# A change to a kernel

A Trainium2 kernel in Tile. Each change is traced through the code before it is run; then its result is given, and at the end why.

## The inputs

From the reference program:

~~~python
D_MODEL = 1024
BATCH = 1
SEQ = 512
DEPTH = 2
MIX_WIDTH = D_MODEL // 2
N_BRANCH = 3
A_HEAD_DIM = 64
A_HEADS = MIX_WIDTH // A_HEAD_DIM
A_WIDTH = A_HEADS * A_HEAD_DIM
A_RANK_W = 64
A_RANK_A = 64
A_RANK_G = 128
A_GN_EPS = 64e-5
B_KEY_DIM = 128
B_VAL_DIM = 128
B_HEADS = MIX_WIDTH // B_VAL_DIM
B_WIDTH = B_HEADS * B_VAL_DIM
B_CHUNK = 64
C_HEAD_DIM = 64
C_HEADS = MIX_WIDTH // C_HEAD_DIM
C_KV_HEADS = 2
C_WIDTH = C_HEADS * C_HEAD_DIM
IDX_HEADS = 4
IDX_DIM = C_HEAD_DIM
TOPK_MAX = 256
Q_BLOCK = 128
ROPE_THETA = 10000.0
D_FF = 2816
CONV_WIDTH = 3
NORM_EPS = 1e-6
A_COLS = 3 * A_WIDTH + A_RANK_W + A_RANK_A + A_RANK_G
B_COLS = 4 * B_WIDTH
C_COLS = C_WIDTH + 2 * C_KV_HEADS * C_HEAD_DIM + IDX_HEADS * IDX_DIM + IDX_DIM + IDX_HEADS
GATE_COLS = N_BRANCH * D_MODEL
IN_COLS = A_COLS + B_COLS + C_COLS + GATE_COLS
kernel_name = 'hybrid_rwkv7_hgrn2_dsa_block'
F32 = jnp.float32
_drawn_inputs = setup_inputs
def setup_inputs(seed: int = 0) -> dict:
    key = jax.random.key(seed)
    ks = iter(jax.random.split(key, 32))
    def nrm(shape, scale):
        return jax.random.normal(next(ks), shape, F32) * scale
    def uni(shape, lo, hi):
        return jax.random.uniform(next(ks), shape, F32, lo, hi)
    f2 = 2 * D_FF
    return {
        'x': nrm((BATCH, SEQ, D_MODEL), 1.0),
        'norm_mix_g': 1.0 + nrm((DEPTH, D_MODEL), 0.02),
        'w_in': nrm((DEPTH, D_MODEL, IN_COLS), D_MODEL ** -0.5),
        'a_mu': uni((DEPTH, A_COLS), 0.0, 1.0),
        'a_w0': uni((DEPTH, A_WIDTH), -5.0, 0.0),
        'a_w_up': nrm((DEPTH, A_RANK_W, A_WIDTH), 0.5 * A_RANK_W ** -0.5),
        'a_a0': nrm((DEPTH, A_WIDTH), 0.5),
        'a_a_up': nrm((DEPTH, A_RANK_A, A_WIDTH), 0.5 * A_RANK_A ** -0.5),
        'a_g_up': nrm((DEPTH, A_RANK_G, A_WIDTH), A_RANK_G ** -0.5),
        'a_k_k': 0.85 + nrm((DEPTH, A_WIDTH), 0.05),
        'a_k_a': 1.0 + nrm((DEPTH, A_WIDTH), 0.05),
        'a_r_k': nrm((DEPTH, A_HEADS, A_HEAD_DIM), 0.1),
        'a_gn_g': 1.0 + nrm((DEPTH, A_WIDTH), 0.02),
        'a_gn_b': nrm((DEPTH, A_WIDTH), 0.02),
        'b_lb_logits': nrm((DEPTH, B_HEADS * B_KEY_DIM), 1.0),
        'b_gn_g': 1.0 + nrm((DEPTH, B_WIDTH), 0.02),
        'w_branch': nrm((DEPTH, N_BRANCH, MIX_WIDTH, D_MODEL), MIX_WIDTH ** -0.5),
        'w_o': nrm((DEPTH, D_MODEL, D_MODEL), D_MODEL ** -0.5),
        'norm_ffn_g': 1.0 + nrm((DEPTH, D_MODEL), 0.02),
        'w_up': nrm((DEPTH, D_MODEL, f2), D_MODEL ** -0.5),
        'conv_w': nrm((DEPTH, CONV_WIDTH, f2), CONV_WIDTH ** -0.5),
        'conv_b': nrm((DEPTH, f2), 0.02),
        'w_down': nrm((DEPTH, D_FF, D_MODEL), D_FF ** -0.5),
        'norm_final_g': 1.0 + nrm((D_MODEL,), 0.02),
    }
def setup_inputs(seed=0):
    import zlib
    import numpy as np
    out = dict(_drawn_inputs(seed))
    spreads = {}
    factors = {'a_w_up': 3.794,
     'a_k_k': 3.387,
     'a_gn_g': 5.715,
     'a_gn_b': 5.148,
     'b_gn_g': 5.258,
     'norm_final_g': 8.461,
     'norm_ffn_g': 5.02,
     'conv_b': 4.824}
    for name, (base, spread) in spreads.items():
        noise = np.random.default_rng([zlib.crc32(name.encode()), seed]).standard_normal(out[name].shape)
        drawn = base * np.exp(spread * noise) if base else spread * noise
        out[name] = __import__('jax').numpy.asarray(drawn.astype(out[name].dtype))
    for name, factor in factors.items():
        out[name] = (out[name] * factor).astype(out[name].dtype)
    return out
~~~

## The kernel

This version passes the check below. Parts that the changes do not touch are left out, as marked.

~~~python
import math
from contextlib import ExitStack, contextmanager
import numpy as np
import concourse.bass as bass
import concourse.tile as tile
from concourse import mybir
from concourse._compat import with_exitstack
F32 = mybir.dt.float32
F32R = mybir.dt.float32r
I32 = mybir.dt.int32
AF = mybir.ActivationFunctionType
ALU = mybir.AluOpType
PSUM = bass.MemoryType.PSUM
P = 128
D = 1024
T = 512
KT = D // P
DEPTH = 2
MW = 512
D_FF = 2816
NF = D_FF // P
A0, B0, C0, G0 = 0, 1792, 3840, 4932
NORM_EPS = 1e-6
A_GN_EPS = 64e-5
CH = 64
NCH = T // CH
NEG = -1e30
FILL = -3e38
SENT = -3.3e38
TOPK = 128
NT, NRAW, NHL, NRT = 46, 3, 5, 3
class Meter:
    def __init__(self, engine):
        self.engine, self.t, self.slack = engine, 0.0, 0.0
    def matmul(self, out, lhsT, rhs, **kw):
        m, n = (math.prod(a.shape[1:]) for a in (lhsT, rhs))
        if rhs.dtype == F32R:
            cost = max(n, 256) / 2400
        else:
            cost = max(n / 600, 0.2 if m > 64 else 0.025)
        self.t += cost
        self.slack += cost * max(0.0, 1.0 - lhsT.shape[0] * m / 8192)
        return self.engine.matmul(out, lhsT, rhs, **kw)
    def transpose(self, *args, **kw):
        self.t += 0.11
        return self.engine.transpose(*args, **kw)
# ... lines 47 to 50 left out
    def step(gen):
        t0, s0 = meter.t, meter.slack
        try:
            wait = next(gen)
        except StopIteration:
            wait = None
        return meter.t - t0, meter.slack - s0, wait
# ... lines 58 to 93 left out
BURST = 0.3
def shape_constants():
    p = np.arange(P)
    cols, parts = {}, []
    def add(name, a):
        a = np.ascontiguousarray(a, np.float32).reshape(P, -1)
        cols[name] = (sum(x.shape[1] for x in parts), a.shape[1])
        parts.append(a)
# ... lines 102 to 123 left out
    rope = np.stack([cos[p % 32], np.where(p[:, None] % 64 < 32, -1.0, 1.0) * sin[p % 32]])
    return np.concatenate(parts, 1), cols, np.ascontiguousarray(rope, np.float32)
CONST, CCOL, ROPE = shape_constants()
CHEAD = CCOL["headsum"][0]
VEC, CONV = {}, 4 * 2 * NF
def _vec_cols():
    at = 0
    for name, n in (("norm_mix_g", 8), ("a_mu", 14), ("a_w0", 4), ("a_a0", 4), ("a_k_k", 4), ("a_k_a", 4),
                    ("a_r_k", 4), ("a_gn_g", 4), ("a_gn_b", 4), ("lb0", 4), ("lb1", 4), ("b_gn_g", 4),
                    ("norm_ffn_g", 8), ("norm_final_g", 8)):
        VEC[name] = (at, n)
        at += n
    return at
NVEC = _vec_cols()
def lay_vectors(g):
    cols = []
    for lay in range(DEPTH):
        rows = {"lb0": g["b_lb_logits"][0], "lb1": g["b_lb_logits"][lay], "norm_final_g": g["norm_final_g"]}
        for name in VEC:
            v = rows[name] if name in rows else g[name][lay]
            cols.append(v.reshape(-1, P).T)
        for j in range(3):
            cols.append(g["conv_w"][lay, j].reshape(-1, P).T)
        cols.append(g["conv_b"][lay].reshape(-1, P).T)
    return np.ascontiguousarray(np.concatenate(cols, 1))
@with_exitstack
def tile_hybrid_trunk(ctx: ExitStack, tc: tile.TileContext, x, vectors, w_in, a_w_up, a_a_up, a_g_up, w_branch, w_o,
# ... lines 151 to 153 left out
    cp = ctx.enter_context(tc.tile_pool(name="cp", bufs=1))
    hp = ctx.enter_context(tc.tile_pool(name="hp", bufs=1))
    wp = ctx.enter_context(tc.tile_pool(name="wp", bufs=2))
    mm = ctx.enter_context(tc.tile_pool(name="mm", bufs=2, space=PSUM))
    lx = [ctx.enter_context(tc.tile_pool(name=f"lx{i}", bufs=3, space=PSUM)) for i in range(2)]
# ... lines 159 to 161 left out
    def prio(kind):
        at[now[-1]] = tc.cur_priority
        now.append(kind)
        tc.cur_priority = at[kind]
        try:
            yield
        finally:
            at[now.pop()] = tc.cur_priority
            tc.cur_priority = at[now[-1]]
    def bank():
        return mm.tile([P, T], F32, name="acc")
    def lane_bank(i):
        return lambda: lx[i].tile([P, T], F32, name=f"lane{i}")
    mbank = lane_bank(0)
    headsel = None
    def tap(name, ap, lo=None):
        if taps and name in taps:
            nc.sync.dma_start(taps[name], ap)
    cst = cp.tile([P, CONST.shape[1]], F32, name="cst")
    vct = cp.tile([P, vectors.shape[1]], F32, name="vct")
    act.dma_start(vct, vectors)
    act.dma_start(cst[:, :CHEAD], consts[:, :CHEAD])
    def cc(name):
        o, n = CCOL[name]
        return cst[:, o:o + n]
# ... lines 187 to 189 left out
    mk = cp.tile([P, 5, 32], I32, name="upmask")
    def row_tiles(tag, dt=F32):
        return [hp.tile([P, T], dt, name=f"{tag}{k}") for k in range(KT)]
# ... lines 193 to 196 left out
    pbd = [cp.tile([P, 4, P], F32, name=f"pbd{i}") for i in range(2)]
    for t_ in pbd:
        pool.memset(t_, 0.0)
    def rsqrt(y, t, x):
        dve.tensor_scalar(y.bitcast(I32), x.bitcast(I32), 1, None, op0=ALU.logical_shift_right)
        dve.tensor_scalar(y.bitcast(I32), y.bitcast(I32), -1, 0x5f3759df, op0=ALU.mult, op1=ALU.add)
        for _ in range(3):
            dve.tensor_mul(t, y, y)
            dve.scalar_tensor_tensor(t, t, -0.5, x, op0=ALU.mult, op1=ALU.mult)
            dve.scalar_tensor_tensor(y, t, 1.5, y, op0=ALU.add, op1=ALU.mult)
    def group_sums(ps, sq, sel, n):
        for w in range(4):
            pe.matmul(ps[:, n * w:n * w + n], sq[:, w * P:(w + 1) * P], sel, start=True, stop=True)
    def spread(ps, y, n):
        m = P // n
        for w in range(4):
            for i in range(n):
                pe.matmul(ps[m * i:m * i + m, w * P:(w + 1) * P], y[:, n * w + i:n * w + i + 1].to_broadcast([P, m]),
                          ident, start=True, stop=True)
    def split(hi, lo, src, eng=None):
        act.copy(hi, src)
        (eng or pool).tensor_sub(lo, src, hi.bitcast(F32))
    ahead = []
    def wload(src):
        if ahead:
            return ahead.pop(0)
        kk, n = src.shape[0] // P, src.shape[1]
        per = max(512 // n, 1)
        parts = []
        with prio("feed"):
            raw = wp.tile([P, 1024], F32, name="wraw", bufs=NRAW)
            vr = raw[:, :kk * n].rearrange("p (k n) -> p k n", n=n)
            nc.sync.dma_start(vr, src.rearrange("(k p) n -> p k n", p=P))
            for k0 in range(0, kk, per):
                k1 = min(k0 + per, kk)
                hi = wp.tile([P, 512], F32R, name="whi", bufs=NHL)
                lo = wp.tile([P, 512], F32R, name="wlo", bufs=NHL)
                vh, vl = (t_[:, :(k1 - k0) * n].rearrange("p (k n) -> p k n", n=n) for t_ in (hi, lo))
                split(vh, vl, vr[:, k0:k1])
                parts += [(vh[:, k], vl[:, k]) for k in range(k1 - k0)]
        return parts
    def big(ps, src, xh, xl, k0=0, first=True, last=True, c0=0, w=None):
        w = w or wload(src)
        n = ps.shape[0]
        for k, (wh, wl) in enumerate(w):
            pe.matmul(ps, wh[:, c0:c0 + n], xh[k0 + k], start=first and k == 0, stop=False)
            pe.matmul(ps, wh[:, c0:c0 + n], xl[k0 + k], start=False, stop=False)
            pe.matmul(ps, wl[:, c0:c0 + n], xh[k0 + k], start=False, stop=last and k == len(w) - 1)
            yield 0.0
    vecs = []
    for lay in range(depth):
        o = lay * (NVEC + CONV)
        vecs.append((vct[:, o:o + NVEC], vct[:, o + NVEC:o + NVEC + CONV].rearrange("p (a b) -> p a b", a=4),
                     cp.tile([P, 64], F32, name=f"vex{lay}")))
    def col(lay, name, i=0):
        o, _ = VEC[name]
        return vecs[lay][0][:, o + i:o + i + 1]
    EX = {}
# ... lines 255 to 257 left out
    def ex(lay, name, i=0):
        o, _ = EX[name]
        return vecs[lay][2][:, o + i:o + i + 1]
    def derive(lay):
        v, _, e = vecs[lay]
        def vv(name):
            o, n = VEC[name]
            return v[:, o:o + n]
        def ee(name):
            o, n = EX[name]
            return e[:, o:o + n]
# ... lines 269 to 274 left out
        if lay > 0:
            d = cp.tile([P, 12], F32, name=f"lbt{lay}")
# ... lines 277 to 284 left out
    for lay in range(depth):
        derive(lay)
    class Norm:
        def __init__(self, pool_, lay, name, hh=None, hl=None):
            self.pool, self.lay, self.name, self.hh, self.hl = pool_, lay, name, hh, hl
            self.acc = pool_.tile([P, T], F32, name="nacc", bufs=1)
        def take(self, k):
            g = col(self.lay, self.name, k)
            act.activation(self.hh[k], h[k], AF.Copy, scale=g)
            dve.scalar_tensor_tensor(self.hl[k], h[k], g, self.hh[k].bitcast(F32), op0=ALU.mult, op1=ALU.subtract)
            self.square(k)
        def square(self, k):
            if k == 0:
                act.activation(self.acc, h[k], AF.Square)
            else:
                sq = self.pool.tile([P, T], F32, name="nsq", bufs=2)
                act.activation(sq, h[k], AF.Square)
                dve.tensor_add(self.acc, self.acc, sq)
        def rows(self):
            rb = cp.tile([P, T], F32, name="nrb")
            ss = mbank()
            group_sums(ss, self.acc, ones[:, 0:1], 1)
            st = self.pool.tile([P, 12], F32, name="nst", bufs=1)
            ms, tt, y1 = (st[:, 4 * i:4 * i + 4] for i in range(3))
            dve.tensor_scalar(ms, ss[:, 0:4], 1.0 / D, NORM_EPS, op0=ALU.mult, op1=ALU.add)
            rsqrt(y1, tt, ms)
            ps = mbank()
            spread(ps, y1, 1)
            dve.tensor_copy(rb, ps)
            self.rb = rb
        def scaled(self, k, u):
            dve.scalar_tensor_tensor(u, h[k], col(self.lay, self.name, k), self.rb, op0=ALU.mult, op1=ALU.mult)
    feed = dict(left=0, src=None, rb=None, tmp=None, then=None, side=None, bank=None)
    def late_bank():
        n = [0]
        def take():
            n[0] += 1
            return bank() if n[0] < 3 else lane_bank(1)()
        return take
    def gates(lay, n, dst):
        g0 = G0 + n * D
        for d in range(KT):
            ps = bank()
            yield from big(ps, w_in[lay, :, g0 + d * P:g0 + d * P + P], uh, ul)
            t_ = rp.tile([P, T], F32, name="rt", bufs=NRT)
            with prio("feed"):
                act.activation(t_, ps, AF.Tanh, scale=0.5)
            act.dma_start(dst[d], t_)
    def merge(lay, n, ys, th, mg, done=None):
# ... lines 334 to 337 left out
        for half in range(4):
            w = wload(w_branch[lay, n, :, half * 256:(half + 1) * 256])
            for j in range(2):
                d = half * 2 + j
                t_ = mg[d] if n == 2 else rp.tile([P, T], F32, name="rt", bufs=NRT)
# ... lines 343 to 352 left out
                with prio("feed"):
# ... lines 354 to 356 left out
                    if done:
                        done(d)
    def project(src, use):
        nonlocal uh, ul
        late = feed["left"] > 0
        ps = feed["bank"]() if late else bank()
        n = src.shape[1]
        ps = ps if n == P else ps[:n]
        if late:
            yield from big(ps, src, *feed["src"])
            feed["left"] -= 1
        else:
            yield from big(ps, src, uh, ul)
        with prio("feed"):
            if late:
                t_ = feed["tmp"]()
                dve.tensor_mul(t_, ps, feed["rb"])
                ps = t_
            r = use(ps)
        if late:
            feed["side"](feed["left"])
            if feed["left"] == 0:
                uh, ul = feed["then"]()
        return r
    def project_c(lay, st):
        hs = row_tiles("h", F32R)
        st.update(q=hs, kh=[t2(f"kh{i}", F32R) for i in range(2)], kl=[t2(f"kl{i}", F32R) for i in range(2)],
                  qi=[t2(f"ci{i}") for i in range(2)], kid=t2("cki"), vn=t2("cvn"),
                  win=mp.tile([P, 4, 4], F32, name="win"))
        cos, sin = t2("cos"), t2("sin")
        act.dma_start(cos, rope_cs[0])
        act.dma_start(sin, rope_cs[1])
        kid, win = st["kid"], st["win"]
        every, lo_, hi_ = slice(0, P), slice(0, 64), slice(64, P)
        c0 = C0
        def rope(ps, n, outs):
            ts = rp.tile([P, T], F32, name="rt", bufs=NRT)
            act.copy(ts[:n], ps[:n])
            tw = rp.tile([P, T], F32, name="rt", bufs=NRT)
            for b in range(n // 32):
                act.dma_start(tw[32 * (b ^ 1):32 * (b ^ 1) + 32], ts[32 * b:32 * b + 32])
            a = rp.tile([P, T], F32, name="ra")
            pool.tensor_mul(a[:n], ts[:n], cos[:n])
            dve.tensor_mul(tw[:n], tw[:n], sin[:n])
            for dst, r in outs:
                dve.tensor_add(dst, a[r], tw[r])
        def keys(ps):
            kd = [t2("kd") for _ in range(2)]
            rope(ps, P, [(kd[0][0:64], lo_), (kd[0][64:P], lo_), (kd[1][0:64], hi_), (kd[1][64:P], hi_)])
            for i in range(2):
                split(st["kh"][i], st["kl"][i], kd[i])
        def queries(j):
            def use(ps):
                qf = t2("qf")
                rope(ps, P, [(qf, every)])
                a, b = st["q"][2 * j], st["q"][2 * j + 1]
                act.copy(a[lo_], qf[lo_])
                pool.tensor_sub(a[hi_], qf[lo_], a[lo_].bitcast(F32))
                act.copy(b[hi_], qf[hi_])
                pool.tensor_sub(b[lo_], qf[hi_], b[hi_].bitcast(F32))
            return use
        def index_keys(ps):
            act.activation(wis[64:68], ps[64:68], AF.Copy, scale=0.0625)
            rope(ps, 64, [(kid[0:64], lo_), (kid[64:P], lo_)])
        wis, vt = t2("wis"), t2("vt")
        def cols(o, n=P):
            return w_in[lay, :, c0 + o:c0 + o + n]
        for j in range(2):
            yield from project(cols(768 + P * j), lambda ps: rope(ps, P, [(st["qi"][j], every)]))
        yield from project(cols(1024, 68), index_keys)
        yield from project(cols(640), lambda ps: act.copy(vt, ps))
        pw = bank()
        for tb in range(4):
            pe.transpose(pw[:, 4 * tb:4 * tb + 4], wis[64:68, tb * P:(tb + 1) * P], ident[64:68, 64:68])
        with prio("feed"):
            dve.tensor_copy(win, pw[:, 0:16].rearrange("p (b c) -> p b c", b=4))
        yield 0.0
        yield from project(cols(512), keys)
        pv = bank()
        for tb in range(4):
            pe.transpose(pv[:, tb * P:(tb + 1) * P], vt[:, tb * P:(tb + 1) * P], ident)
        with prio("feed"):
            dve.tensor_copy(st["vn"], pv)
        yield 0.0
        for j in range(4):
            yield from project(cols(P * j), queries(j))
    def select(st, tb, cbank):
        qi, kid, win = st["qi"], st["kid"], st["win"]
        S = P * (tb + 1)
        sc = t2("sc")
        for ih in range(4):
            b = 64 * (ih % 2)
            ps = cbank()
            pe.matmul(ps[:, :S], qi[ih // 2][b:b + 64, tb * P:(tb + 1) * P], kid[b:b + 64, :S], start=True, stop=True)
            rl = t2("rl")
            act.activation(rl[:, :S], ps[:, :S], AF.Relu)
            wc = win[:, tb, ih:ih + 1]
            if ih == 0:
                dve.tensor_scalar_mul(sc[:, :S], rl[:, :S], wc)
            else:
                dve.scalar_tensor_tensor(sc[:, :S], rl[:, :S], wc, sc[:, :S], op0=ALU.mult, op1=ALU.add)
            yield 0.8
        dve.tensor_add(sc[:, S - P:S], sc[:, S - P:S], cc("causal_fill"))
        m8 = mp.tile([P, 8], F32, name="m8")
        for _ in range(TOPK // 8):
            dve.max(m8, sc[:, :S])
            dve.match_replace(sc[:, :S], m8, sc[:, :S], SENT)
            yield S * 2.1e-3 + 0.3
        dve.tensor_scalar(sc[:, :S], sc[:, :S], SENT, NEG, op0=ALU.not_equal, op1=ALU.mult)
        st["bias", tb] = sc
    def attend(st, tb, lbank, y):
        q, kh, kl = st["q"], st["kh"], st["kl"]
        vn = st["vn"].rearrange("p (b c) -> p b c", b=4)
        if tb == 0:
            y.update({i: t2(f"yc{i}") for i in range(4)})
        bias = st["bias", tb] if tb else cc("causal_neg")
        S = P * (tb + 1)
        c_ = slice(tb * P, (tb + 1) * P)
        for kv in range(2):
            pr = [t2("pr") for g in range(4)]
            for g in range(4):
                hd = 4 * kv + g
# ... lines 479 to 482 left out
                st_ = mp.tile([P, 4], F32, name="cst", bufs=4)
# ... lines 484 to 493 left out
            def values(sb):
                for par in range(2):
                    pe.matmul(yp[64 * par:64 * par + 64, :256], vn[:, sb, kv * 64:kv * 64 + 64],
                              pts[sb][:, par * 256:par * 256 + 256], start=(sb == 0), stop=(sb == tb))
            for sb in range(tb + 1):
                pt = lbank()
                for g in range(4):
                    pe.transpose(pt[:, ((g % 2) * 2 + g // 2) * P:((g % 2) * 2 + g // 2 + 1) * P],
                                 pr[g][:, sb * P:(sb + 1) * P], ident)
                pts.append(t2("pts"))
                act.copy(pts[sb], pt)
                yield 0.4
                if sb:
                    values(sb - 1)
                    yield 0.3
            yield 0.6
            values(tb)
            for i in range(2):
                act.copy(y[2 * kv + i][:, c_], yp[:, i * P:(i + 1) * P])
        if tb == 3:
            tap("yc", y[0])
        yield 0.5
    DC = -math.exp(-0.5)
    def shift_mix(lay, mt, dst):
        def use(ps):
            act.activation(dst, ps, AF.Copy, scale=ex(lay, "omu", mt))
            dve.scalar_tensor_tensor(dst[:, 1:], ps[:, :T - 1], col(lay, "a_mu", mt), dst[:, 1:], op0=ALU.mult,
                                     op1=ALU.add)
        return use
    def common_a(lay, st):
        wa, gd = t2("wa"), t2("gd")
        for j, dst in enumerate((wa, gd)):
            yield from project(w_in[lay, :, A0 + 1536 + P * j:A0 + 1664 + P * j], shift_mix(lay, 12 + j, dst))
        act.activation(wa[0:64], wa[0:64], AF.Tanh)
        act.activation(gd, gd, AF.Tanh, scale=0.5)
        dve.tensor_scalar(gd, gd, 0.5, 0.5, op0=ALU.mult, op1=ALU.add)
        st["com"] = (wa, gd)
    def project_a(lay, pr, st):
        ts = []
        for i, nm in enumerate("rkv"):
            c0 = A0 + 512 * i + P * pr
            ts.append(t2(f"a{nm}"))
            yield from project(w_in[lay, :, c0:c0 + P], shift_mix(lay, 4 * i + pr, ts[-1]))
        st["rkv", pr] = ts
    def pair_a(lay, pr, st, lane, mbank, y):
        s2 = t2
        cbank = mbank
        r, k, v = st["rkv", pr]
        wa, gd = st["com"]
        c_ = slice(pr * P, (pr + 1) * P)
        wup = mp.tile([P, 2, P], F32, name="wug", bufs=2)
        with prio("feed"):
            act.dma_start(wup[0:64, 0], a_w_up[lay, :, c_])
            act.dma_start(wup[64:P, 0], a_a_up[lay, :, c_])
            act.dma_start(wup[:, 1], a_g_up[lay, :, c_])
        def ch(t):
            return t.rearrange("p (c t) -> p c t", t=CH)
        zw = mbank()
        pe.matmul(zw, wup[0:64, 0], wa[0:64], start=True, stop=True)
        ld = s2("ld")
        act.activation(ld, zw, AF.Tanh, bias=ex(lay, "w0h", pr), scale=0.5)
        dve.tensor_scalar(ld, ld, 0.5 * DC, 0.5 * DC, op0=ALU.mult, op1=ALU.add)
        cum = s2("cum")
        reset = s2("reset")
        pool.memset(reset, 1.0)
        pool.memset(ch(reset)[:, :, 0:1], 0.0)
        dve.tensor_tensor_scan(cum, reset, ld, 0.0, ALU.mult, ALU.add)
        za = mbank()
        pe.matmul(za, wup[64:P, 0], wa[64:P], start=True, stop=True)
        th = s2("ath")
        act.activation(th, za, AF.Tanh, bias=ex(lay, "a0h", pr), scale=0.5)
        gam = mp.tile([P, NCH, CH + 1], F32, name=f"gam{lane}")
        pool.memset(gam[:, :, 0:1], 1.0)
        act.activation(gam[:, :, 1:], ch(cum), AF.Exp)
        ig = s2("ig")
        act.activation(ig, cum, AF.Exp, scale=-1.0)
        yield 0.7
        sq = s2("asq")
        act.activation(sq, k, AF.Square, scale=col(lay, "a_k_k", pr))
        ks = mbank()
        group_sums(ks, sq, headsel, 2)
        rs = mp.tile([P, 24], F32, name=f"ars{lane}")
# ... lines 576 to 579 left out
        spread(kb, rs[:, 8:16], 2)
        kkn = s2("kkn")
        dve.scalar_tensor_tensor(kkn, k, col(lay, "a_k_k", pr), kb, op0=ALU.mult, op1=ALU.mult)
        km = s2("km")
        dve.tensor_scalar(km, th, ex(lay, "kah", pr), ex(lay, "okah", pr), op0=ALU.mult, op1=ALU.add)
        dve.tensor_mul(km, km, k)
        dve.tensor_scalar(th, th, 0.5, 0.5, op0=ALU.mult, op1=ALU.add)
        yield 3.0
        AR = [s2("AR").rearrange("p (c a t) -> p c a t", a=2, t=CH) for _ in range(2)]
        BK = [s2("BK").rearrange("p (c a t) -> p c a t", a=2, t=CH) for _ in range(2)]
# ... lines 590 to 600 left out
        def AR_(rows, c):
            return AR[c // 4][rows, c % 4]
        def BK_(rows, c):
            return BK[c // 4][rows, c % 4]
        def pack(name, n):
            p_ = s2(name).rearrange("p (n c t) -> p n c t", n=2, t=32)
            return [p_[:, i] for i in range(n)]
        (N, U), (Tt, X) = pack("NU", 2), pack("TX", 2)
        L21 = mp.tile([P, NCH, 32], F32, name=f"L21{lane}")
        def half_bank():
            return mbank()[:, :P].rearrange("p (c t) -> p c t", t=32)
        def bc(name):
            return cc(name).unsqueeze(1).to_broadcast([P, 4, 32])
        def quad(fn, n):
            for c in range(4):
                for q in range(4):
                    fn(c, q, slice(32 * q, 32 * q + 32))
                if c % 2:
                    yield n if c == 3 else 0.0
        def sub(q):
            return slice(64 * (q // 2), 64 * (q // 2) + 64), slice(32 * (q % 2), 32 * (q % 2) + 32)
# ... lines 622 to 624 left out
            def f(c, q, o):
                rows, sb = sub(q)
                pe.matmul(pn[o, c], BK[g][rows, c, 0, sb], AR[g][rows, c, 0, sb], start=True, stop=True,
                          tile_position=(rows.start, o.start))
# ... lines 629 to 645 left out
        VV = [s2("VV").rearrange("p (c d) -> p c d", c=4) for _ in range(2)]
        BKn = [s2("BKn").rearrange("p (c d) -> p c d", c=4) for _ in range(2)]
        for g in range(2):
            pv = cbank()
            for c in range(4):
                pe.matmul(pv[64:P, c * P:(c + 1) * P], v[:, (4 * g + c) * CH:(4 * g + c + 1) * CH], cc("center"),
                          start=True, stop=True)
            act.copy(VV[g][64:P], pv[64:P].rearrange("p (c d) -> p c d", c=4))
            pb = cbank()
            for c in range(4):
                pe.transpose(pb[:, c * P:(c + 1) * P], BK[g][:, c].rearrange("p a t -> p (a t)"), ident)
            act.copy(BKn[g], pb.rearrange("p (c d) -> p c d", c=4))
            yield 0.2
        Gs = [[s2("Gs").rearrange("p (c d) -> p c d", c=4) for _ in range(2)] for _ in range(2)]
        gmask = cc("gmask").unsqueeze(1).to_broadcast([P, 4, P])
        for hd in range(2):
            rows = slice(64 * hd, 64 * hd + 64)
            for g in range(2):
                pg = cbank()
                for c in range(4):
                    pe.matmul(pg[:, c * P:(c + 1) * P], BK[g][rows, c].rearrange("p a t -> p (a t)"),
                              AR[g][rows, c].rearrange("p a t -> p (a t)"), start=True, stop=True)
                dve.tensor_mul(Gs[hd][g], pg.rearrange("p (c d) -> p c d", c=4), gmask)
                yield 0.2
        bv = s2("bv")
        dve.scalar_tensor_tensor(bv, r, col(lay, "a_r_k", pr), km, op0=ALU.mult, op1=ALU.mult)
        def late_parts():
            bs = cbank()
            pe.matmul(bs, cc("headsum"), bv, start=True, stop=True)
            dve.tensor_mul(bv, bs, v)
            yield
            pk = cbank()
            for c in range(NCH):
                for hd in range(2):
                    rows = slice(64 * hd, 64 * hd + 64)
                    pe.matmul(pk[rows, c * CH:(c + 1) * CH], Gs[hd][c // 4][64:P, c % 4, 0:64],
                              VV[c // 4][64:P, c % 4, rows], start=True, stop=True)
            act.copy(LV, ch(pk))
            yield
        LV = s2("LV").rearrange("p (c t) -> p c t", t=CH)
        parts = late_parts()
        for m in (2, 4, 8, 16):
            for g in range(2):
                cg = slice(4 * g, 4 * g + 4)
                px = half_bank()
                yield from quad(lambda c, q, o: pe.matmul(px[o, c], N[o, 4 * g + c], Tt[o, 4 * g + c], start=True,
                                                          stop=True, tile_position=(o.start, o.start)), 0.3 * g)
                dve.tensor_mul(X[:, cg], px, bc(f"low{m}"))
            for g in range(2):
                cg = slice(4 * g, 4 * g + 4)
                pt = half_bank()
                yield from quad(lambda c, q, o: pe.matmul(pt[o, c], U[o, 4 * g + c], X[o, 4 * g + c], start=True,
                                                          stop=True, tile_position=(o.start, o.start)), 0.6 * g)
                dve.tensor_add(Tt[:, cg], Tt[:, cg], pt)
# ... lines 700 to 724 left out
        SS = s2("SS").rearrange("p (c t) -> p c t", t=CH)
        for c in range(NCH):
# ... lines 727 to 730 left out
            else:
# ... lines 732 to 735 left out
                p1s = mp.tile([P, CH], F32, name=f"p1s{lane}")
# ... lines 737 to 747 left out
            if c < NCH - 1:
# ... lines 749 to 755 left out
                else:
                    Sg = mp.tile([P, CH], F32, name=f"Sg{lane}")
# ... lines 758 to 760 left out
        Y = [mbank()[:, :256].rearrange("p (b d) -> p b d", d=64) for _ in range(2)]
        for c in range(NCH):
            o = slice(64 * (c % 2), 64 * (c % 2) + 64)
            for hd in range(2):
                rows = slice(64 * hd, 64 * hd + 64)
                if c > 0:
                    pe.matmul(Y[hd][o, c // 2], AR_(rows, c)[:, 1], SS[rows, c], start=True, stop=False)
                pe.matmul(Y[hd][o, c // 2], Gs[hd][c // 4][:, c % 4, 64:P], VV[c // 4][:, c % 4, rows], start=c == 0,
                          stop=True)
            if c % 2:
                yield 0.0 if c < 7 else 4.5
        rs = mp.tile([P, 24], F32, name=f"ars{lane}")
        sq = s2("asq").rearrange("p (h b d) -> p h b d", h=2, d=64)
        yn = s2("yn").rearrange("p (b d) -> p b d", d=P)
        for hd in range(2):
            act.activation(sq[:, hd], Y[hd], AF.Square)
# ... lines 777 to 783 left out
        for b in range(4):
            pe.transpose(yp[:, b * P:(b + 1) * P], yn[:, b], ident)
        yt = s2("yt")
        dve.tensor_scalar(yt, yp, col(lay, "a_gn_g", pr), col(lay, "a_gn_b", pr), op0=ALU.mult, op1=ALU.add)
        pool.tensor_add(yt, yt, bv)
        gps = mbank()
        pe.matmul(gps, wup[:, 1], gd, start=True, stop=True)
        dve.tensor_mul(yt, yt, gps)
        act.dma_start(y[pr], yt)
        tap(f"ya{pr}", yt)
        yield 0.5
    def project_b(lay, hd, st):
        def cols(i):
            return w_in[lay, :, B0 + 512 * i + P * hd:B0 + 512 * i + P * hd + P]
        q, g, vi = t2("bq"), t2("bg"), t2("bvi")
        F, k = t2("bF"), t2("bk")
        def silu(ps):
            act.activation(g, ps, AF.Tanh, scale=0.5)
            dve.scalar_tensor_tensor(g, g, 1.0, ps, op0=ALU.add, op1=ALU.mult)
        def values(ps):
            act.copy(vt, ps)
        vt = t2("vt")
        yield from project(cols(2), values)
        yield from project(cols(1), lambda ps: gate_b(lay, hd, ps, F, k))
        yield from project(cols(0), lambda ps: act.copy(q, ps))
        pv = bank()
        for tb in range(4):
            pe.transpose(pv[:, tb * P:(tb + 1) * P], vt[:, tb * P:(tb + 1) * P], ident)
        with prio("feed"):
            dve.tensor_copy(vi, pv)
        yield 0.0
        yield from project(cols(3), silu)
        st["b", hd] = (q, F, k, g, vi.rearrange("p (b c) -> p b c", b=4))
    def gate_b(lay, hd, ps, F, k):
        sp = rp.tile([P, T], F32, name="ra")
# ... lines 819 to 821 left out
        dve.scalar_tensor_tensor(F, ps, 0.0, sp, op0=ALU.min, op1=ALU.subtract)
        dve.scalar_tensor_tensor(k, ps, 0.0, sp, op0=ALU.max, op1=ALU.add)
# ... lines 824 to 832 left out
    def head_b(lay, hd, st, lane, mbank, y):
        q, F, k, g, vi = st["b", hd]
        s2, cbank = t2, mbank
        pb = pbd[lane]
        def acc32(lhs, rhs):
            ps = mbank()
            for w in range(16):
                o = slice(32 * (w % 4), 32 * (w % 4) + 32)
                pe.matmul(ps[o, 32 * (w // 4):32 * (w // 4) + 32], lhs[:, 32 * w:32 * w + 32],
                          rhs[:, 32 * w:32 * w + 32], start=True, stop=True, tile_position=(0, o.start))
            return ps[:, :P].rearrange("p (w t) -> p w t", t=32)
        d32 = mp.tile([P, 4, 32], F32, name=f"d32{lane}")
        dve.tensor_mul(d32, acc32(k, q), cc("eye32").unsqueeze(1).to_broadcast([P, 4, 32]))
        off1 = off2 = None
        for lv in range(9):
            m = 1 << lv
            nb = T // (2 * m)
            def lu(t):
                tv = t.rearrange("p (b u m) -> p b u m", u=2, m=m)
                return tv[:, :, 0], tv[:, :, 1]
# ... lines 853 to 856 left out
            X, E = s2("bX"), s2("bE")
# ... lines 858 to 904 left out
        ops = cbank()
        def pv(w, sb, scores, first=False, last=False):
            pe.matmul(ops[:, w * P:(w + 1) * P], scores, vi[:, sb], start=first, stop=last)
        for w in range(4):
# ... lines 909 to 916 left out
        rs = mp.tile([P, 12], F32, name=f"brs{lane}")
# ... lines 918 to 932 left out
    def ffn_up(lay, fw, hh, hl, hidden):
        cw = vecs[lay][1]
        def conv(ps, j):
            c = fw.tile([P, T], F32, name="fc", bufs=6)
            act.activation(c, ps, AF.Identity, bias=cw[:, 3, j:j + 1], scale=cw[:, 2, j:j + 1])
            dve.scalar_tensor_tensor(c[:, 1:], ps[:, :T - 1], cw[:, 1, j:j + 1], c[:, 1:], op0=ALU.mult, op1=ALU.add)
            dve.scalar_tensor_tensor(c[:, 2:], ps[:, :T - 2], cw[:, 0, j:j + 1], c[:, 2:], op0=ALU.mult, op1=ALU.add)
            return c
        for jb in range(NF):
            cg = drain(project(w_up[lay, :, jb * P:jb * P + P], lambda ps: conv(ps, jb)))
            act.activation(cg, cg, AF.Silu)
            o = D_FF + jb * P
            cv = drain(project(w_up[lay, :, o:o + P], lambda ps: conv(ps, NF + jb)))
            dve.tensor_mul(cv, cv, cg)
            hh[jb], hl[jb] = hidden(jb)
            split(hh[jb], hl[jb], cv)
    def ffn_down(lay, hh, hl, done):
        for d in range(KT):
            ps = bank()
            for k0, k1 in ((0, 8), (8, 16), (16, NF)):
                drain(big(ps, w_down[lay, k0 * P:k1 * P, d * P:d * P + P], hh, hl, k0=k0, first=k0 == 0,
                          last=k1 == NF))
            dve.tensor_add(h[d], h[d], ps)
            done(d)
    headsel = cc("headsum").rearrange("p (h d) -> p h d", h=2)[:, :, 0]
    def drain(gen):
        while True:
            try:
                next(gen)
            except StopIteration as e:
                return e.value
    def tapped(name):
        if taps and lay == 0 and name in taps:
            for k in range(KT):
                nc.sync.dma_start(taps[name][:, k], h[k])
    uh, ul = row_tiles("uh", F32R), row_tiles("ul", F32R)
    with tc.tile_pool(name="n0", bufs=1) as n0:
# ... lines 970 to 973 left out
            nrm = Norm(n0, 0, "norm_mix_g", uh, ul)
            for k in range(KT):
                nrm.take(k)
            nrm.rows()
            ahead += [first, wload(w_in[0, :, A0 + 1536 + P:A0 + 1536 + 2 * P])]
            nc.sync.dma_start(cst[:, CHEAD:], consts[:, CHEAD:])
        for i, m in enumerate((1, 2, 4, 8, 16)):
            dve.tensor_copy(mk[:, i], cc(f"up{m}"))
            upmask[m] = mk[:, i]
    for lay in range(depth):
        with ExitStack() as ls:
            mp = ls.enter_context(tc.tile_pool(name="mp", bufs=1))
            rp = ls.enter_context(tc.tile_pool(name="rp", bufs=1))
            def t2(name, dt=F32):
                return mp.tile([P, T], dt, name=name, tag="t", bufs=NT)
            for k in range(KT):
                act.dma_start(hold[k], h[k])
            us = [t2("us") for _ in range(KT)]
            def side(left, us=us):
                for k in {4: range(0, 2), 3: range(2, 4), 2: range(4, 6), 1: range(6, 8)}.get(left, ()):
                    nrm.scaled(k, us[k])
            def resplit(us=us):
                a, b = row_tiles("uh", F32R), row_tiles("ul", F32R)
                for k in range(KT):
                    split(a[k], b[k], us[k], dve)
                return a, b
            feed.update(left=5, src=(uh, ul), rb=nrm.rb, tmp=lambda: t2("late"), then=resplit, side=side,
                        bank=late_bank())
            st, ys = {}, {0: y_out[0], 1: y_out[1], 2: {}}
            mg = []
            def pair_tiles():
                return [t2(f"yh{i}", F32R) for i in range(4)], [t2(f"yl{i}", F32R) for i in range(4)]
            def ysplit(n):
                def make():
                    yh, yl = pair_tiles()
                    for i in range(4):
                        y = ys[n][i]
                        if n < 2:
                            y = t2("yr")
                            act.dma_start(y, ys[n][i])
                        split(yh[i], yl[i], y)
                    return yh, yl
                return make
            def halve(k):
                if k == 0:
                    st["m"] = row_tiles("uh", F32R), row_tiles("ul", F32R)
                mh, ml = (t_[k] for t_ in st["m"])
                act.activation(mh, mg[k], AF.Copy, scale=0.5)
                dve.scalar_tensor_tensor(ml, mg[k], 0.5, mh.bitcast(F32), op0=ALU.mult, op1=ALU.subtract)
# ... lines 1023 to 1043 left out
        with ExitStack() as fs:
            fb = fs.enter_context(tc.tile_pool(name="fb", bufs=1))
            fw = fs.enter_context(tc.tile_pool(name="fw", bufs=2))
            def hidden(j):
                return fb.tile([P, T], F32R, name=f"hh{j}"), fb.tile([P, T], F32R, name=f"hl{j}")
# ... lines 1049 to 1062 left out
            def side(left):
                for k in {3: range(0, 2), 2: range(2, 5), 1: range(5, 8)}.get(left, ()):
                    u = fw.tile([P, T], F32, name="fu", bufs=2)
                    nrm.scaled(k, u)
                    split(uh[k], ul[k], u)
            feed.update(left=4, src=(gh, gl), rb=nrm.rb, tmp=lambda: fw.tile([P, T], F32, name="fc", bufs=6),
# ... lines 1069 to 1081 left out
    with tc.tile_pool(name="op", bufs=1) as op:
        for k in range(KT):
            u = op.tile([P, T], F32, name=f"o{k}")
            nrm.scaled(k, u)
            (nc.sync if k % 2 else act).dma_start(out[k], u)
_INS = ["x", "vectors", "w_in", "a_w_up", "a_a_up", "a_g_up", "w_branch", "w_o", "w_up", "w_down", "consts", "rope"]
def layouts(inputs):
    g = {name: np.asarray(a) for name, a in inputs.items()}
    g["x"] = np.ascontiguousarray(g["x"][0].T).reshape(KT, P, T)
    g["vectors"] = lay_vectors(g)
    g["consts"], g["rope"] = CONST, ROPE
    return {name: np.ascontiguousarray(g[name]) for name in _INS}
def kernel(**inputs):
# ... lines 1095 to 1098 left out
    for name, a in layouts(inputs).items():
        arrays[f"in_{name}_dram"] = a
        args.append(nc.dram_tensor(f"in_{name}_dram", a.shape, mybir.dt.from_np(a.dtype), kind="ExternalInput").ap())
    args.append(nc.dram_tensor("out_dram", (KT, P, T), F32, kind="ExternalOutput").ap())
# ... lines 1103 to 1107 left out
~~~

## The check

Each version is built for the chip and then run in the instruction-level simulator with its race detector on. The run must end, and the outputs must be finite and agree with the reference within bounds. A version can fail by a data race, a semaphore race, a deadlock, NaN or inf, wrong values, a read of memory that it has not written, or a refusal by the build. The simulator fills memory that was never written with NaN and refuses most reads of bytes that still belong to an earlier tile. Tile gives a tile its slot at its first write; tiles of one tag take their slots in the order in which the code first writes them, while other ready work may be reordered; a deadlock over slots is found when the kernel is built.

## Change 1, to the kernel above

~~~diff
--- before.py
+++ after.py
@@ -28,7 +28,7 @@
 FILL = -3e38
 SENT = -3.3e38
 TOPK = 128
-NT, NRAW, NHL, NRT = 46, 3, 5, 3
+NT, NRAW, NHL, NRT = 46, 2, 5, 3
 class Meter:
     def __init__(self, engine):
         self.engine, self.t, self.slack = engine, 0.0, 0.0
@@ -381,12 +381,12 @@
     def project_c(lay, st):
         hs = row_tiles("h", F32R)
         st.update(q=hs, kh=[t2(f"kh{i}", F32R) for i in range(2)], kl=[t2(f"kl{i}", F32R) for i in range(2)],
-                  qi=[t2(f"ci{i}") for i in range(2)], kid=t2("cki"), vn=t2("cvn"),
+                  qi=[t2(f"ci{i}", F32R) for i in range(4)], kih=t2("kih", F32R), kil=t2("kil", F32R), vn=t2("cvn"),
                   win=mp.tile([P, 4, 4], F32, name="win"))
         cos, sin = t2("cos"), t2("sin")
         act.dma_start(cos, rope_cs[0])
         act.dma_start(sin, rope_cs[1])
-        kid, win = st["kid"], st["win"]
+        win = st["win"]
         every, lo_, hi_ = slice(0, P), slice(0, 64), slice(64, P)
         c0 = C0
         def rope(ps, n, outs):
@@ -405,11 +405,11 @@
             rope(ps, P, [(kd[0][0:64], lo_), (kd[0][64:P], lo_), (kd[1][0:64], hi_), (kd[1][64:P], hi_)])
             for i in range(2):
                 split(st["kh"][i], st["kl"][i], kd[i])
-        def queries(j):
+        def queries(dst, j):
             def use(ps):
                 qf = t2("qf")
                 rope(ps, P, [(qf, every)])
-                a, b = st["q"][2 * j], st["q"][2 * j + 1]
+                a, b = st[dst][2 * j], st[dst][2 * j + 1]
                 act.copy(a[lo_], qf[lo_])
                 pool.tensor_sub(a[hi_], qf[lo_], a[lo_].bitcast(F32))
                 act.copy(b[hi_], qf[hi_])
@@ -417,12 +417,14 @@
             return use
         def index_keys(ps):
             act.activation(wis[64:68], ps[64:68], AF.Copy, scale=0.0625)
+            kid = t2("cki")
             rope(ps, 64, [(kid[0:64], lo_), (kid[64:P], lo_)])
+            split(st["kih"], st["kil"], kid)
         wis, vt = t2("wis"), t2("vt")
         def cols(o, n=P):
             return w_in[lay, :, c0 + o:c0 + o + n]
         for j in range(2):
-            yield from project(cols(768 + P * j), lambda ps: rope(ps, P, [(st["qi"][j], every)]))
+            yield from project(cols(768 + P * j), queries("qi", j))
         yield from project(cols(1024, 68), index_keys)
         yield from project(cols(640), lambda ps: act.copy(vt, ps))
         pw = bank()
@@ -439,15 +441,17 @@
             dve.tensor_copy(st["vn"], pv)
         yield 0.0
         for j in range(4):
-            yield from project(cols(P * j), queries(j))
+            yield from project(cols(P * j), queries("q", j))
     def select(st, tb, cbank):
-        qi, kid, win = st["qi"], st["kid"], st["win"]
+        qi, kih, kil, win = st["qi"], st["kih"], st["kil"], st["win"]
+        c_ = slice(tb * P, (tb + 1) * P)
         S = P * (tb + 1)
         sc = t2("sc")
         for ih in range(4):
             b = 64 * (ih % 2)
             ps = cbank()
-            pe.matmul(ps[:, :S], qi[ih // 2][b:b + 64, tb * P:(tb + 1) * P], kid[b:b + 64, :S], start=True, stop=True)
+            pe.matmul(ps[:, :S], qi[ih][:, c_], kih[:, :S], start=True, stop=False)
+            pe.matmul(ps[:, :S], qi[ih][b:b + 64, c_], kil[b:b + 64, :S], start=False, stop=True)
             rl = t2("rl")
             act.activation(rl[:, :S], ps[:, :S], AF.Relu)
             wc = win[:, tb, ih:ih + 1]
@@ -522,12 +526,18 @@
         return use
     def common_a(lay, st):
         wa, gd = t2("wa"), t2("gd")
+        ws, as_, gh, gl = (t2(n, F32R) for n in ("ws", "as", "gh", "gl"))
         for j, dst in enumerate((wa, gd)):
             yield from project(w_in[lay, :, A0 + 1536 + P * j:A0 + 1664 + P * j], shift_mix(lay, 12 + j, dst))
         act.activation(wa[0:64], wa[0:64], AF.Tanh)
         act.activation(gd, gd, AF.Tanh, scale=0.5)
         dve.tensor_scalar(gd, gd, 0.5, 0.5, op0=ALU.mult, op1=ALU.add)
-        st["com"] = (wa, gd)
+        split(gh, gl, gd)
+        act.copy(ws[0:64], wa[0:64])
+        pool.tensor_sub(ws[64:P], wa[0:64], ws[0:64].bitcast(F32))
+        act.copy(as_[64:P], wa[64:P])
+        pool.tensor_sub(as_[0:64], wa[64:P], as_[64:P].bitcast(F32))
+        st["com"] = (ws, as_, gh, gl)
     def project_a(lay, pr, st):
         ts = []
         for i, nm in enumerate("rkv"):
@@ -539,17 +549,21 @@
         s2 = t2
         cbank = mbank
         r, k, v = st["rkv", pr]
-        wa, gd = st["com"]
+        ws, as_, gh, gl = st["com"]
         c_ = slice(pr * P, (pr + 1) * P)
-        wup = mp.tile([P, 2, P], F32, name="wug", bufs=2)
+        wup = mp.tile([P, 3, P], F32, name="wug")
+        wuh, wul = mp.tile([P, 3, P], F32R, name="wuh", bufs=2), mp.tile([P, 3, P], F32R, name="wul", bufs=2)
         with prio("feed"):
-            act.dma_start(wup[0:64, 0], a_w_up[lay, :, c_])
-            act.dma_start(wup[64:P, 0], a_a_up[lay, :, c_])
-            act.dma_start(wup[:, 1], a_g_up[lay, :, c_])
+            for i, w in enumerate((a_w_up, a_a_up)):
+                act.dma_start(wup[0:64, i], w[lay, :, c_])
+                act.dma_start(wup[64:P, i], w[lay, :, c_])
+            act.dma_start(wup[:, 2], a_g_up[lay, :, c_])
+            split(wuh, wul, wup)
         def ch(t):
             return t.rearrange("p (c t) -> p c t", t=CH)
         zw = mbank()
-        pe.matmul(zw, wup[0:64, 0], wa[0:64], start=True, stop=True)
+        pe.matmul(zw, wuh[:, 0], ws, start=True, stop=False)
+        pe.matmul(zw, wul[0:64, 0], ws[0:64], start=False, stop=True)
         ld = s2("ld")
         act.activation(ld, zw, AF.Tanh, bias=ex(lay, "w0h", pr), scale=0.5)
         dve.tensor_scalar(ld, ld, 0.5 * DC, 0.5 * DC, op0=ALU.mult, op1=ALU.add)
@@ -559,7 +573,8 @@
         pool.memset(ch(reset)[:, :, 0:1], 0.0)
         dve.tensor_tensor_scan(cum, reset, ld, 0.0, ALU.mult, ALU.add)
         za = mbank()
-        pe.matmul(za, wup[64:P, 0], wa[64:P], start=True, stop=True)
+        pe.matmul(za, wuh[:, 1], as_, start=True, stop=False)
+        pe.matmul(za, wul[64:P, 1], as_[64:P], start=False, stop=True)
         th = s2("ath")
         act.activation(th, za, AF.Tanh, bias=ex(lay, "a0h", pr), scale=0.5)
         gam = mp.tile([P, NCH, CH + 1], F32, name=f"gam{lane}")
@@ -669,9 +684,12 @@
                 yield 0.2
         bv = s2("bv")
         dve.scalar_tensor_tensor(bv, r, col(lay, "a_r_k", pr), km, op0=ALU.mult, op1=ALU.mult)
+        bvh, bvl = s2("bvh", F32R), s2("bvl", F32R)
+        split(bvh, bvl, bv)
         def late_parts():
             bs = cbank()
-            pe.matmul(bs, cc("headsum"), bv, start=True, stop=True)
+            pe.matmul(bs, headsum, bvh, start=True, stop=False)
+            pe.matmul(bs, headsum, bvl, start=False, stop=True)
             dve.tensor_mul(bv, bs, v)
             yield
             pk = cbank()
@@ -787,7 +805,9 @@
         dve.tensor_scalar(yt, yp, col(lay, "a_gn_g", pr), col(lay, "a_gn_b", pr), op0=ALU.mult, op1=ALU.add)
         pool.tensor_add(yt, yt, bv)
         gps = mbank()
-        pe.matmul(gps, wup[:, 1], gd, start=True, stop=True)
+        pe.matmul(gps, wuh[:, 2], gh, start=True, stop=False)
+        pe.matmul(gps, wuh[:, 2], gl, start=False, stop=False)
+        pe.matmul(gps, wul[:, 2], gh, start=False, stop=True)
         dve.tensor_mul(yt, yt, gps)
         act.dma_start(y[pr], yt)
         tap(f"ya{pr}", yt)
@@ -954,6 +974,8 @@
                           last=k1 == NF))
             dve.tensor_add(h[d], h[d], ps)
             done(d)
+    headsum = cp.tile([P, P], F32R, name="hsum")
+    act.copy(headsum, cc("headsum"))
     headsel = cc("headsum").rearrange("p (h d) -> p h d", h=2)[:, :, 0]
     def drain(gen):
         while True:
~~~

### Trace

1. The diff, in order.
   - `NRAW` 3 to 2: tag "wraw" has two slots.
   - `project_c`: `qi` becomes four F32R tiles; `kih`, `kil` replace the stored `kid`. All are in tag "t".
   - `queries(dst, j)`: writes `st[dst][2j]` and `[2j+1]`.
   - `index_keys`: local "cki", then a split.
   - `select`: two F32R matmuls per bank.
   - `common_a`: new `ws`, `as_`, `gh`, `gl`; `st["com"]` is a 4-tuple.
   - `pair_a`: "wug" [P,3,P] with one slot, "wuh" and "wul" with two; `zw`, `za`, `gps` become F32R groups; new `bvh`, `bvl`.
   - `late_parts`: `bs` from `headsum`, two matmuls.
   - Setup: `headsum`, a new F32R tile "hsum" in `cp`, filled by `act.copy` before `headsel`.

2. `NRAW`. For a 1024x128 source kk=8, n=128, per=4. One raw tile is written by one DMA and read by two splits, k 0..3 and 4..7. Does the third load close a cycle? Its DMA waits for load 1's slot, whose last readers are load 1's own splits. Those need "whi"/"wlo" slots, which earlier weight matmuls release, not a later raw tile. The raw ring closes; its cost is time.

3. `queries` for the index heads. For j=0, `a`=`qi[0]` and `b`=`qi[1]`; for j=1, `qi[2]` and `qi[3]`. `a[lo_]` holds the rounded head and `a[hi_]` its remainder; `b[hi_]` holds the rounded head and `b[lo_]` the remainder. Both halves of each tile are written. The pool subtractions take both inputs from the same partitions and touch only SBUF. The loop's `j` is passed as an argument, so it is not captured late.

4. `index_keys` and `select`. `rope(ps, 64, ...)` writes `kid[0:64]` and `kid[64:P]` with the same keys, so the split fills all 128 rows of `kih` and `kil`. At ih=0, b=0, `qi[0]` against `kih` over K=128 gives (hi+lo)·kh, and rows 0..63 against `kil` give hi·kl. At ih=1, b=64 and rows 64..127 of `qi[1]` are its hi part. At ih=3, `qi[3]` also has hi at 64. tb=3 uses S=512, one 2 KiB bank. Start is on the first matmul only, covering the same columns and all 128 partitions as the second, so the accumulate rule that the Trainium skill's PSUM page states is kept. The dropped product is lo·lo. This closes.

5. `common_a`. `ws[0:64]` is hi of the tanh rows and `ws[64:P]` its remainder; `as_[64:P]` is hi of the other rows and `as_[0:64]` its remainder. `wup[:,0]` holds `a_w_up` in both halves and `wup[:,1]` holds `a_a_up` in both; `wup[:,2]` is the 128-row gate weight. Thus `wuh[:,0]` with `ws` is wh·(hi+lo), and `wul[0:64,0]` with `ws[0:64]` is wl·hi. For `za` the hi rows are 64..127, matching `wul[64:P,1]`. `gps` has the three usual products with one start. All 5 DMAs cover 3x128 columns by 128 rows before the split reads them. The values are right.

6. "wug" with one slot. Pair 1's DMA waits for pair 0's split, which reads only pair 0's DMA output and writes a fresh "wuh" slot. The third pair's "wuh" waits for the first pair's `gps`, the lifetime that "wug" had with two slots. No new cycle appears in the printed lines. The order of the pairs is in left-out lines.

7. Tag "t", still 46 slots. Long-lived growth: `qi` +2, key tiles +1, com +2, and `bvh`/`bvl` +2 per pair until `late_parts`. At that point a lane holds about `v`, AR 2, NU, TX, VV 2, BKn 2, Gs 4, `bv`, `bvh`, `bvl`: 16 instead of 14. With com that makes 20. What else is live then depends on the phase order, which is left out. The question of a slot deadlock stays open, neither shown nor excluded.

8. Space. "wug" was 2·1024=2048 bytes; now 1536 + 2·1536 + 2·1536 = 7680. "hsum" adds 512, and one "wraw" slot frees 4096. Net +2048 bytes per partition; the total cannot be formed from the printed lines.

9. `late_parts`. `headsum` [P,P] is F32R, as are `bvh` and `bvl`, both filled by `split` before `parts` is advanced. `bs` has one start and one stop. The block of ones-like selectors should be exact in F32R; the constant's definition is left out. The operands are legal, provided `headsum` holds the constant.

10. Who fills `headsum`? `act.copy(headsum, cc("headsum"))` reads `cst[:, o:o+n]` with o = `CCOL["headsum"][0]`. And `CHEAD = CCOL["headsum"][0]`, the same number. The only printed load ahead of it is `act.dma_start(cst[:, :CHEAD], consts[:, :CHEAD])`, which ends at column CHEAD-1. The 128 columns from CHEAD are therefore outside it entirely.

11. Is another load in time? The rest comes by `nc.sync.dma_start(cst[:, CHEAD:], consts[:, CHEAD:])`, inside the "n0" pool, after `nrm.rows()` and the two `wload` entries of `ahead`. The copy is written before `def drain`, before `uh, ul = row_tiles(...)` and before "n0" opens. Tile derives dependencies from the code's order of accesses: the copy is a read that precedes the write, so the DMA is made to wait for the copy, not the copy for the DMA. Reordering cannot rescue it; it would break that write-after-read edge. Lines 187 to 189 are left out and could touch `cst` only by duplicating a load that the code later performs in full.

12. Why did the older line at that place do no harm? `headsel = cc("headsum").rearrange(...)` only builds a view; its first read is `group_sums(ks, sq, headsel, 2)` in `pair_a`, traced after the late DMA. `Norm.rows()` uses `ones[:, 0:1]`, not the head selector, and the mask copies `cc(f"up{m}")` come after the "n0" block. The new copy is the first printed instruction to read at or beyond CHEAD before its load. It has no operand that delays it past the DMA.

13. What follows? `cst` has its slot from the early DMA, so the address is real but those bytes have never been written; the simulator has them as NaN. The read itself is the fault, at the start of the run. If it went on, `headsum` would feed `bs`, then `bv` and `yt`, so non-finite values would follow.

14. Weighing. The unwritten read in steps 10 to 12 is met on every schedule and at the very beginning. The slot count in step 7 and the space in step 8 could stop the build earlier, but nothing printed shows either. Expected: failure as a read of memory never written, with NaN on the way as the other face of the same fault.

Verdict before the run: it reads memory that it has not written, or goes out of bounds (chance of passing: 4 in 100).

### Result

The version read memory that it had not written, or went out of bounds.

~~~text
RuntimeError: Attempt to read data for sbuf tensor cst_73 (id: 6) accessed memory that's uninitialized
~~~

## Trying a fix

Steps 10 and 11 found this: the tensor `cst_73` is the tile `cst`, and the uninitialized bytes are its 128 columns from `CHEAD`, read by the change's `act.copy(headsum, cc("headsum"))`. The copy has to follow the load of `cst[:, CHEAD:]` in the code.

~~~diff
--- before.py
+++ after.py
@@ -976,5 +976,4 @@
             done(d)
     headsum = cp.tile([P, P], F32R, name="hsum")
-    act.copy(headsum, cc("headsum"))
     headsel = cc("headsum").rearrange("p (h d) -> p h d", h=2)[:, :, 0]
     def drain(gen):
@@ -1003,4 +1002,5 @@
             dve.tensor_copy(mk[:, i], cc(f"up{m}"))
             upmask[m] = mk[:, i]
+        act.copy(headsum, cc("headsum"))
     for lay in range(depth):
         with ExitStack() as ls:
~~~

The copy now stands beside the mask copies, after the late load, so Tile makes it wait for that DMA; `late_parts` reads `headsum` only afterwards. No tile is added. The failure came in the simulator, so slots and space had already passed the build, though moving one copy can reorder other work. The remaining risk is a fault hidden behind the early stop: a race among the new splits, or index scores rounded differently enough to alter the selection. Chance of passing: 83 in 100.

The patched version passed the check.

The run confirms that the copy ordered behind the load of `cst[:, CHEAD:]` closes the fault, and that no other fault stops the check; the patched version was not run on a chip. The patch cures it: the added wait is the true dependency on the constant. All of the change is kept, with `NT` 46 and `NRAW` 2.

## Why change 1 failed

The deciding rule comes from Tile's tracking: dependencies follow the code's order of accesses, so a read of bytes that no earlier instruction writes waits for no load of them, and the later load waits for the read instead. Before the change, the printed uses of `headsum` before the load built only a view, and the `bs` matmul read the constant later, in `late_parts`. A chip would be harmed: the copy would take whatever bytes SBUF held, and the `bs` products would be wrong unless those bytes happened to equal the constant (not run).

The trace in hindsight. Steps 10 and 11 decided it, and they hold. Step 12 misplaces the mask copies: `for i, m in enumerate((1, 2, 4, 8, 16)):` is indented inside the "n0" block. They do come after the late load, so its conclusion stands.

Step 7 rested on left-out phase order and step 8 on an unformed total. The failing version got through the build with 46 slots and two raw tiles, so neither stopped it there, and the patched version passed with the same counts.

To carry over. When a change adds an instruction that reads a tile, check that writes covering every byte it reads stand earlier in the code, especially where the tile is loaded in parts; building a view is not a read.
